# A change to a kernel

A Trainium2 kernel in raw Bass. Each change is traced through the code before it is run; then its result is given, and at the end why.

## The inputs

From the reference program:

~~~python
D_MODEL = 1024
BATCH = 1
SEQ = 256
DEPTH = 2
N_MIXERS = 2
MIX_WIDTH = D_MODEL
MEM_TOKENS = 256
MEM_HEADS = 4
MEM_WIDTH = MIX_WIDTH // 4
MEM_HEAD_DIM = MEM_WIDTH // MEM_HEADS
MAIN_WIDTH = MIX_WIDTH - MEM_WIDTH
ML_HEADS = 4
ML_HEAD_DIM = MAIN_WIDTH // ML_HEADS
ML_CHUNK = 64
CONV_WIDTH = 4
MLA_HEADS = 6
MLA_NOPE = 128
MLA_ROPE = 64
MLA_QK = MLA_NOPE + MLA_ROPE
MLA_V = MAIN_WIDTH // MLA_HEADS
Q_LORA = 384
KV_LORA = 128
ROPE_THETA = 10000.0
Q_BLOCK = 128
D_FF = 3584
N_EXPERTS = 8
TOP_K = 2
EPS = 1e-6
ML_IN = 4 * MAIN_WIDTH + 2 * ML_HEADS + MEM_WIDTH
MLA_IN = Q_LORA + KV_LORA + MLA_ROPE + MEM_WIDTH
kernel_name = "hybrid_mlstm_mla_memory_moe"
_drawn_inputs = setup_inputs
def setup_inputs(seed: int = 0) -> dict:
    key = jax.random.key(seed)
    ks = iter(jax.random.split(key, 48))
    f32 = jnp.float32
    nrm = lambda shape, fan_in: jax.random.normal(next(ks), shape, f32) * fan_in ** -0.5
    gain = lambda n: 1.0 + 0.02 * jax.random.normal(next(ks), (n,), f32)
    x = jax.random.normal(next(ks), (BATCH, SEQ, D_MODEL), f32)
    mem = jax.random.normal(next(ks), (BATCH, MEM_TOKENS, D_MODEL), f32)
    offset = jax.random.randint(next(ks), (BATCH, 1), 0, 1024, dtype=jnp.int32)
    positions = offset + jnp.arange(SEQ, dtype=jnp.int32)[None, :]
    return {
        "x": x, "mem": mem, "positions": positions,
        "mem_norm": gain(D_MODEL), "w_mem_kv": nrm((D_MODEL, 2 * MEM_WIDTH), D_MODEL),
        "ln_mix0": gain(D_MODEL), "w_in0": nrm((D_MODEL, ML_IN), D_MODEL),
        "conv_w0": nrm((CONV_WIDTH, 2 * MAIN_WIDTH), CONV_WIDTH),
        "b_i0": 0.1 * jax.random.normal(next(ks), (ML_HEADS,), f32),
        "b_f0": 3.0 + 0.1 * jax.random.normal(next(ks), (ML_HEADS,), f32),
        "h_norm0": gain(ML_HEAD_DIM), "mq_norm0": gain(MEM_HEAD_DIM), "mk_norm0": gain(MEM_HEAD_DIM),
        "w_out0": nrm((MIX_WIDTH, D_MODEL), MIX_WIDTH),
        "ln_ffn0": gain(D_MODEL), "w_gate0": nrm((D_MODEL, D_FF), D_MODEL),
        "w_up0": nrm((D_MODEL, D_FF), D_MODEL), "w_down0": nrm((D_FF, D_MODEL), D_FF),
        "ln_mix1": gain(D_MODEL), "w_in1": nrm((D_MODEL, MLA_IN), D_MODEL),
        "cq_norm1": gain(Q_LORA), "ckv_norm1": gain(KV_LORA),
        "w_uq1": nrm((Q_LORA, MLA_HEADS * MLA_QK), Q_LORA),
        "w_ukv1": nrm((KV_LORA, MLA_HEADS * (MLA_NOPE + MLA_V)), KV_LORA),
        "q_norm1": gain(MLA_QK), "k_norm1": gain(MLA_QK),
        "mq_norm1": gain(MEM_HEAD_DIM), "mk_norm1": gain(MEM_HEAD_DIM),
        "w_out1": nrm((MIX_WIDTH, D_MODEL), MIX_WIDTH),
        "ln_ffn1": gain(D_MODEL), "w_router1": nrm((D_MODEL, N_EXPERTS), D_MODEL),
        "we_gate1": nrm((N_EXPERTS, D_MODEL, D_FF), D_MODEL),
        "we_up1": nrm((N_EXPERTS, D_MODEL, D_FF), D_MODEL),
        "we_down1": nrm((N_EXPERTS, D_FF, D_MODEL), D_FF),
    }
def setup_inputs(seed=0):
    import zlib
    import numpy as np
    out = dict(_drawn_inputs(seed))
    spreads = {}
    factors = {'mem_norm': 3.296,
     'b_i0': 64.0,
     'mq_norm0': 8.0,
     'mk_norm0': 4.388,
     'ln_mix1': 3.004,
     'cq_norm1': 4.691,
     'ckv_norm1': 3.122,
     'q_norm1': 2.763,
     'k_norm1': 4.873,
     'mq_norm1': 8.0,
     'mk_norm1': 8.0,
     'ln_ffn1': 4.959}
    for name, (base, spread) in spreads.items():
        noise = np.random.default_rng([zlib.crc32(name.encode()), seed]).standard_normal(out[name].shape)
        drawn = base * np.exp(spread * noise) if base else spread * noise
        out[name] = __import__('jax').numpy.asarray(drawn.astype(out[name].dtype))
    for name, factor in factors.items():
        out[name] = (out[name] * factor).astype(out[name].dtype)
    return out
~~~

## The kernel

This version passes the check below. Parts that the changes do not touch are left out, as marked.

~~~python
from contextlib import ExitStack
import concourse.bass as bass
from concourse import mybir
F32 = mybir.dt.float32
F32R = mybir.dt.float32r
I32 = mybir.dt.int32
ALU = mybir.AluOpType
ACT = mybir.ActivationFunctionType
AX = mybir.AxisListType.X
P = 128
EPS = 1e-6
ROPE_THETA = 10000.0
# ... lines 13 to 31 left out
):
    _, S, D = x.shape
    TB = S // P
    KD = D // P
    MH = 4
    MEMW = w_mem_kv.shape[1] // 2
    MD = MEMW // MH
    MAIN = D - MEMW
# ... lines 40 to 44 left out
    NOPE = 128
    ROPE = MD
    HALF = ROPE // 2
    QKD = q_norm1.shape[0]
    AH = w_uq1.shape[1] // QKD
    VD = MAIN // AH
    QL = w_uq1.shape[0]
# ... lines 52 to 59 left out
    with ExitStack() as ctx:
        sem_of = {}
        def sem(name):
            if name not in sem_of:
                sem_of[name] = ctx.enter_context(nc.semaphore(name))
            return sem_of[name]
        def sb(name, shape, dt=F32, scope=ctx):
            return scope.enter_context(nc.sbuf_tensor(name, shape, dt))
        B = [ctx.enter_context(nc.psum_tensor(f"bank{i}", [P, 512], F32)) for i in range(8)]
# ... lines 69 to 74 left out
        xr = sb("xr", [P, TB, D])
        ident = sb("ident", [P, P])
        ones = sb("ones", [P, P])
        upto = sb("upto", [P, 2, P])
        before = sb("before", [P, P])
# ... lines 80 to 87 left out
        qrope_bc = sb("qrope_bc", [P, ROPE])
# ... lines 89 to 91 left out
        w_router = sb("w_router", [P, KD, NE])
        wr_hi = sb("wr_hi", [P, KD, NE], F32R)
# ... lines 94 to 99 stand in the diff
        small = sb("small", [P, 64])
        msmall = sb("msmall", [P, 4, TB * MH])
# ... lines 102 to 107 left out
        G = {name: a for name, (a, _) in rows.items()}
# ... lines 109 to 111 left out
        with part:
# ... lines 113 to 117 left out
            og = sb("og", [P, TB, MAIN], scope=part)
# ... lines 119 to 121 left out
            late = sb("late", [P, D], scope=part)
            headsel = sb("headsel", [LH, LH, P], scope=part)
        part = ExitStack()
        with part:
            c1 = sb("c1", [P, TB, QL + P], scope=part)
            c2 = sb("c2", [P, TB, ROPE + MEMW], scope=part)
            qS = sb("qS", [P, TB, AH, QKD], scope=part)
            kS = sb("kS", [P, TB, AH, NOPE], scope=part)
            vS = sb("vS", [P, TB, AH, VD], scope=part)
            rotq = sb("rotq", [P, TB, AH, ROPE], scope=part)
            rotk = sb("rotk", [P, TB, AH, ROPE], scope=part)
            kr = sb("kr", [P, 4, TB, ROPE], scope=part)
            scr = sb("scr", [P, AH, 384], scope=part)
            qT = sb("qT", [P, AH, S], scope=part)
            kT = sb("kT", [P, AH, S], scope=part)
            qrT = sb("qrT", [P, AH // 2, S], scope=part)
            krT = sb("krT", [P, AH // 2, S], scope=part)
# ... lines 139 to 162 left out
        flat3 = lambda t: t.rearrange("p a b -> p (a b)")
        pT = flat(qS[:, :, :, :]).rearrange("p (h c) -> p h c", h=AH)
        mem_rows = (flat3(decay[:, :, :])[:, 0:D], late[:, :])
        kmTs_0, kmTs_1 = km[:, :, :], c1[:, 0, :].rearrange("p (a s) -> p a s", a=2)
        pm = lambda t, hd: flat3(xr[:, :, :])[:, (t * MH + hd) * S:(t * MH + hd + 1) * S]
        pmT_0 = lambda hd: flat3(og[:, :, :])[:, hd * 512:(hd + 1) * 512] if hd < 3 else late[:, 0:512]
        pmT_1 = lambda hd: flat3(qT[:, :, :])[:, hd * 512:(hd + 1) * 512] if hd < 3 else flat3(kT[:, :, :])[:, 0:512]
        chunks = []
        def add_chunk(view_shape, src):
            chunks.append((view_shape, src))
            return len(chunks) - 1
        def k_halves(w, c0, n):
# ... lines 175 to 185 left out
        C_FFN = len(chunks)
        FFN_CHUNKS = 6 * NF
        C_IN1 = C_FFN + FFN_CHUNKS
# ... lines 189 to 192 left out
        C_UQ = C_IN1 + len(chunks)
        for t in range(3):
            add_chunk((QL // P, 384), w_uq1.rearrange("(k p) n -> p k n", p=P)[:, :, 384 * t:384 * t + 384])
        C_UKV = C_IN1 + len(chunks)
        for t in range(3):
            add_chunk((2, 256), w_ukv1.rearrange("p (t a n) -> p t a n", t=3, a=2)[:, t])
        C_OUT1 = C_IN1 + len(chunks)
# ... lines 200 to 224 left out
        TILE_OUT0, TILE_IN1, TILE_OUT1 = 5, 7, 15
        tile_bank = lambda t, tb: B[4 + 2 * (t % 2) + tb]
        def copied(t):
            return t + 1 if t <= TILE_OUT0 else t
# ... lines 229 to 318 left out
        def _(pool):
            n = 0
            def step(ins):
                nonlocal n
                n += 1
                ins.then_inc(sem("pool_step"), 1)
# ... lines 325 to 349 left out
            pool.memset(small[:, 0:2], 0.0).then_inc(sem("consts_ready"), 1)
        @block.tensor
# ... lines 352 to 359 stand in the diff
                        for kk in (k, k + 1):
                            last = pe.transpose(B[bank0 + k // 2][:, (kk - k) * S + t * P:(kk - k) * S + (t + 1) * P],
# ... lines 362 to 397 left out
            def proj(parts, n, ready=None, between=None, rows_first=False):
                t = tiles[0]
                tiles[0] += 1
                if t >= 2:
                    pe.wait_ge(sem("tile_evacuated"), copied(t - 2))
                columns(parts, n, [tile_bank(t, tb) for tb in range(TB)], ready, between, rows_first)
# ... lines 404 to 406 left out
                pe.wait_ge(sem("tile_evacuated"), copied(t - 2))
# ... lines 408 to 415 left out
            def full(c, n):
                return [(c, (KD // 2, n), range(0, 4)), (c + 1, (KD // 2, n), range(4, 8))]
# ... lines 418 to 430 left out
                pe.wait_ge(sem("tile_evacuated"), 1)
# ... lines 432 to 482 left out
            def mem_scores(layer, kmTs):
                pe.wait_ge(sem("mem_ops_ready"), layer + 1)
                for hd in range(MH):
                    r = slice(MD * (hd % 2), MD * (hd % 2) + MD)
                    for t in range(TB):
                        last = mm(B[hd][:, t * S:(t + 1) * S], qmT[r, hd // 2, t * P:(t + 1) * P],
                                  kmTs[r, hd // 2, :], True, True)
                    last.then_inc(sem("mem_scores"), 1)
            def mem_turned(layer):
                for hd in range(MH):
                    pe.wait_ge(sem("mem_probs"), MH * layer + hd + 1)
                    for t in range(TB):
                        for mb in range(2):
                            last = pe.transpose(B[hd][:, (t * 2 + mb) * P:(t * 2 + mb + 1) * P],
                                                pm(t, hd)[:, mb * P:(mb + 1) * P], ident[:, :])
                    last.then_inc(sem("mem_pT_psum"), 1)
            def mem_sums(layer, pmT):
                for hd in range(MH):
                    pe.wait_ge(sem("mem_pT"), MH * layer + hd + 1)
                    for t in range(TB):
                        for mb in range(2):
                            last = mm(B[0][:, (t * MH + hd) * MD:(t * MH + hd + 1) * MD],
                                      pmT(hd)[:, (t * 2 + mb) * P:(t * 2 + mb + 1) * P],
                                      vm[:, mb, hd * MD:(hd + 1) * MD], mb == 0, mb == 1)
                last.then_inc(sem("mem_out_psum"), 1)
            def head_blocks(hd):
                b = QB * (hd // 2)
# ... lines 510 to 512 left out
            def head_scores():
                pe.wait_ge(sem("mem_added"), 1)
# ... lines 515 to 522 left out
            def head_sums():
                for hd in range(LH):
                    pe.wait_ge(sem("mweights_ready"), hd + 1)
                    bank = B[hd]
                    mm(bank[:, 0:LD + 1], decay[:, hd, 0:P], vA[:, 0, hd, 0:LD + 1], True, True)
                    mm(bank[:, S:S + LD + 1], decay[:, hd, P:S], vA[:, 0, hd, 0:LD + 1], True, False)
                    mm(bank[:, S:S + LD + 1], decay[:, hd, S:S + P], vA[:, 1, hd, 0:LD + 1], False, True).then_inc(
                        sem("mnum_psum"), 1)
# ... lines 531 to 537 left out
            pe.wait_ge(sem("tile_evacuated"), 3)
# ... lines 539 to 587 left out
            for t in range(TB):
                for half in range(2):
                    for j in range(4):
# ... lines 591 to 594 left out
                        if (t, half) == (TB - 1, 1):
# ... lines 596 to 606 stand in the diff
            pe.wait_ge(sem("tile_evacuated"), copied(TILE_IN1 + 1))
            for pair in range(2):
                for t in range(TB):
                    last = pe.transpose(B[2][:, pair * S + t * P:pair * S + (t + 1) * P],
# ... lines 611 to 631 stand in the diff
                        last = pe.transpose(B[b0 + j // 2][:, (j % 2) * S + t * P:(j % 2) * S + (t + 1) * P],
# ... lines 633 to 650 stand in the diff
                    q, k = slice(t * P, (t + 1) * P), slice(0, (t + 1) * P)
# ... lines 652 to 677 stand in the diff
                    pe.wait_ge(sem("xT_ready"), 26 + k // 2 + 1)
# ... lines 679 to 786 left out
        def _(act):
            steps = [0]
            def step(ins):
                steps[0] += 1
                ins.then_inc(sem("act_step"), 1)
            def settle():
                act.wait_ge(sem("act_step"), steps[0])
# ... lines 794 to 801 left out
            def splits_to(p):
                while done[0] <= p:
                    split_high(done[0], shape_of(done[0] // 2))
                    done[0] += 1
# ... lines 806 to 815 left out
                            act.wait_ge(sem("rows_added"), rows_added[0])
                        r = slice(half * 512, (half + 1) * 512)
                        sumsq(h[:, t, r], 2 * t + half, xr[:, t, r]).then_inc(sem("sumsq_ready"), 1)
# ... lines 819 to 835 left out
                sumsq(mem_rows[t], t, flat3(xT_hi[:, :, :])[:, t * D:(t + 1) * D]).then_inc(sem("sumsq_ready"), 1)
            for t in range(TB):
                act.wait_ge(sem("x_here"), 16 * TB)
                sumsq(h[:, t, :], TB + t, xr[:, t, :]).then_inc(sem("sumsq_ready"), 1)
# ... lines 840 to 854 left out
            ins.then_inc(sem("tile_evacuated"), 1)
            def qk_out(t):
# ... lines 857 to 863 left out
                for q in range(QB):
                    b = QB * t + q
                    w = (TAPS - 1) * QKB + b
                    ins = act.activation(qkT[:, b, :], B[2 * (t % 2) + q // 2][:, (q % 2) * S:(q % 2 + 1) * S], ACT.Copy,
                                         scale=convw[:, w:w + 1])
# ... lines 869 to 877 left out
            act.activation(gr[:, 5, :], gr[:, 5, :], ACT.Exp, scale=-1.0).then_inc(sem("gate_rows_ready"), 1)
            splits_to(2 * C_QK + 11)
            act.wait_ge(sem("kmT_psum"), 1)
            act.activation(kmT[:, :, :].rearrange("p a s -> p (a s)"), B[4][:, :], ACT.Copy).then_inc(sem("kmT_ready"), 1)
            qk_out(1)
            splits_to(2 * C_QK + 15)
            for hd in range(LH):
                act.wait_ge(sem("decay_exp"), hd + 1)
                act.activation(decay[:, hd, :], decay[:, hd, :], ACT.Exp, scale=-1.0).then_inc(sem("decay_ready"), 1)
# ... lines 887 to 890 left out
            def mem_exps(layer):
                act.wait_ge(sem("mem_bias"), layer + 1)
                for hd in range(MH):
                    for t in range(TB):
                        c = t * MH + hd
                        ins = act.activation(pm(t, hd), B[hd][:, t * S:(t + 1) * S], ACT.Exp,
                                             bias=msmall[:, 1, c:c + 1], scale=msmall[:, 0, c:c + 1],
                                             accum_out=msmall[:, 2, c:c + 1])
                    ins.then_inc(sem("mem_probs"), 1)
            def mem_turned(layer, pmT):
                for hd in range(MH):
                    act.wait_ge(sem("mem_pT_psum"), MH * layer + hd + 1)
                    act.activation(pmT(hd), B[hd][:, :], ACT.Copy).then_inc(sem("mem_pT"), 1)
            def values_out(t):
                whole(C_V + 2 * t + 2)
                for tb in range(TB):
                    ins = act.activation(vA[:, tb, 2 * t:2 * t + 2, 0:LD],
                                         tile_bank(1 + t, tb)[:, 0:384].rearrange("p (h d) -> p h d", h=2), ACT.Copy)
                ins.then_inc(sem("tile_evacuated"), 1)
            def gates_out(t):
# ... lines 911 to 913 left out
                ins.then_inc(sem("tile_evacuated"), 1)
# ... lines 915 to 939 left out
            act.activation(sin[:, :, :], angle[:, 2, :, :], ACT.Sin).then_inc(sem("rope_ready"), 1)
            act.activation(cos[:, :, :], angle[:, 3, :, :], ACT.Sin).then_inc(sem("rope_ready"), 1)
            splits_to(2 * C_FFN + 3)
            norm_rows(("tile_evacuated", (copied(TILE_OUT0),) * TB))
# ... lines 944 to 951 left out
            def high_act(c, more, n):
                act.wait_ge(sem("act_done"), n + 1)
                act.wait_ge(piece_used, 2 * (c + more))
                act.activation(aT_hi[:, :, :].rearrange("p q s -> p (q s)"), act_f[:, :], ACT.Copy).then_inc(
# ... lines 956 to 978 left out
            norm_rows(("half_added", (1, 2)))
            splits_to(2 * C_IN1 + 3)
# ... lines 981 to 1036 stand in the diff
                    c = t * AH + hd
                    part_s = scr[:, hd, 0:P] if t == 0 else scr[:, hd, P:P + S]
                    ins = act.activation(part_s, part_s, ACT.Exp, bias=small[:, 12 + c:13 + c], scale=small[:, c:c + 1],
                                         accum_out=small[:, 24 + c:25 + c])
# ... lines 1041 to 1052 stand in the diff
            act.activation(rt[:, 8, :, 0:1], rt[:, 7, :, 0:1], ACT.Exp).then_inc(sem("top_exp"), 1)
            def gathered(u):
                for b in range(2):
                    act.wait_ge(sem("gather_psum"), 2 * u + b + 1)
                    for kk in range(4):
                        k = 4 * b + kk
                        ins = act.activation(xT_hi[:, k, 0:P], B[b][:, kk * P:(kk + 1) * P], ACT.Copy,
                                             scale=gains[:, G["ffn1"] + k:G["ffn1"] + k + 1])
# ... lines 1061 to 1066 left out
            def e_high(n):
                act.wait_ge(sem("eaT_psum"), n + 1)
                act.activation(aT_hi[:, :, 0:P], B[2][:, :].rearrange("p (q s) -> p q s", q=FB), ACT.Copy).then_inc(
                    sem("eaT_hi"), 1)
            def unit(u, last=False):
# ... lines 1072 to 1079 left out
                act.activation(gslot[:, :], B[3][:, S:S + 1], ACT.Copy).then_inc(sem("turned"), 1)
# ... lines 1081 to 1118 left out
        def _(dve):
            steps = [0]
            def step(ins):
                steps[0] += 1
                ins.then_inc(sem("dve_step"), 1)
            def settle():
                dve.wait_ge(sem("dve_step"), steps[0])
            def chain(ins):
                step(ins)
                settle()
# ... lines 1129 to 1134 left out
            def splits_to(p):
                while done[0] <= p:
                    split_low(done[0], shape_of(done[0] // 2))
                    done[0] += 1
            def variance(n, width, c0=0):
                chain(dve.tensor_scalar(stat[:, 1, c0:c0 + n], stat[:, 0, c0:c0 + n], 1.0 / width, EPS, ALU.mult, ALU.add))
            def rsqrt(n, c0=0):
                v, t, r = stat[:, 1, c0:c0 + n], stat[:, 2, c0:c0 + n], stat[:, 4, c0:c0 + n]
                chain(dve.tensor_scalar(t.bitcast(I32), v.bitcast(I32), 1, None, ALU.logical_shift_right))
                chain(dve.tensor_scalar(r.bitcast(I32), t.bitcast(I32), -1.0, RSQRT_BITS, ALU.mult, ALU.add))
                for i in range(3):
                    chain(dve.tensor_tensor(t, r, r, ALU.mult))
                    chain(dve.scalar_tensor_tensor(out=t, in0=t, scalar=0.25 ** i, in1=v, op0=ALU.mult, op1=ALU.mult))
                    chain(dve.scalar_tensor_tensor(out=r, in0=t, scalar=-3.0, in1=r, op0=ALU.add, op1=ALU.mult))
                chain(dve.tensor_scalar(r, r, -0.125, None, ALU.mult))
# ... lines 1150 to 1152 left out
                dve.wait_ge(sem("sumsq_ready"), sums[0])
# ... lines 1154 to 1158 left out
                        sem("rows_normed"), 1)
# ... lines 1160 to 1170 left out
                dve.wait_ge(sem("sumsq_ready"), TB * (n + 1))
# ... lines 1172 to 1176 left out
                        sem("rows_normed"), 1)
# ... lines 1178 to 1188 left out
            def head_sums(src, dst, scratch):
                chain(dve.tensor_tensor(scratch, src, src, ALU.mult))
                chain(dve.tensor_reduce(dst, scratch, AX, ALU.add))
            kmv = km[:, :, :].rearrange("p t (h d) -> p (t h) d", h=MH)
            head_sums(kmv, stat[:, 0, 0:TB * MH], og[:, 0, 0:TB * MEMW].rearrange("p (n d) -> p n d", n=TB * MH))
            dve.wait_ge(sem("tile_evacuated"), 1)
# ... lines 1195 to 1261 left out
            def mem_max(layer):
                for hd in range(MH):
                    dve.wait_ge(sem("mem_scores"), MH * layer + hd + 1)
                    step(dve.tensor_reduce(msmall[:, 3, hd:hd + MH + 1:MH],
                                           B[hd][:, :].rearrange("p (t s) -> p t s", t=TB), AX, ALU.max))
                settle()
                dve.scalar_tensor_tensor(out=msmall[:, 1, :], in0=msmall[:, 3, :], scalar=-1.0, in1=msmall[:, 0, :],
                                         op0=ALU.mult, op1=ALU.mult).then_inc(sem("mem_bias"), 1)
# ... lines 1270 to 1277 left out
                    ALU.mult).then_inc(sem("mem_added"), 1)
# ... lines 1279 to 1293 left out
                dve.wait_ge(sem("tile_evacuated"), 4 + t)
# ... lines 1295 to 1336 left out
            for i, shift in ((2, 0.0), (3, 0.25)):
# ... lines 1338 to 1345 left out
                if shift:
                    chain(dve.tensor_scalar(angle[:, i], angle[:, i], HALF_PI, None, ALU.add))
                chain(dve.tensor_scalar(angle[:, i], angle[:, i], PI_BOUND, -PI_BOUND, ALU.min, ALU.max))
# ... lines 1349 to 1354 stand in the diff
                    if half and tb == 0:
                        first_rows[0] += 1
# ... lines 1357 to 1361 left out
                    if half:
                        ins.then_inc(sem("rows_added"), 1)
                if not half:
                    ins.then_inc(sem("tile_evacuated"), 1)
# ... lines 1366 to 1379 left out
            def low_act(n):
                dve.wait_ge(sem("aT_hi_ready"), n + 1)
                dve.tensor_tensor(aT_lo[:, :, :].rearrange("p q s -> p (q s)"), act_f[:, :],
                                  F(aT_hi[:, :, :]).rearrange("p q s -> p (q s)"), ALU.subtract).then_inc(sem("aT_ready"), 1)
# ... lines 1384 to 1394 left out
            for j in range(4, 8):
                split_low(p0 + j, UP)
# ... lines 1397 to 1402 stand in the diff
            low_act(NF - 1)
            done[0] = 2 * C_IN1
            splits_to(2 * C_IN1 + 1)
            for t in range(TB):
                for half in range(2):
                    if (t, half) == (TB - 1, 1):
                        dve.wait_ge(piece_used, 2 * C_IN1)
                    else:
                        dve.wait_ge(sem("ffn_out"), 2 * t + half + 1)
# ... lines 1412 to 1456 stand in the diff
            def rotate(dst, src, t1, t2, c, s):
                (a, b), (da, db) = halves(src), halves(dst)
                step(dve.tensor_tensor(t1, a, c, ALU.mult))
                chain(dve.tensor_tensor(t2, b, s, ALU.mult))
                chain(dve.tensor_tensor(da, t1, t2, ALU.subtract))
                step(dve.tensor_tensor(t1, b, c, ALU.mult))
# ... lines 1463 to 1492 stand in the diff
            step(dve.tensor_tensor(kv, kv, rk.unsqueeze(2).to_broadcast([P, H12, NOPE]), ALU.mult))
            rkv = rk.rearrange("p (t h) -> p t h", t=TB)
            for t in range(TB):
                step(dve.tensor_tensor(rotk[:, t], kr[:, 2, t, :].unsqueeze(1).to_broadcast([P, AH, ROPE]),
                                       rkv[:, t].unsqueeze(2).to_broadcast([P, AH, ROPE]), ALU.mult))
# ... lines 1498 to 1503 stand in the diff
                chain(dve.tensor_tensor(scr[:, hd, :].rearrange("p (b c) -> p b c", b=3),
# ... lines 1505 to 1507 left out
                chain(dve.tensor_tensor(top[:, 1:2], top[:, 1:2], top[:, 2:3], ALU.max))
# ... lines 1509 to 1514 stand in the diff
            dve.wait_ge(sem("heads_psum"), 1)
# ... lines 1516 to 1525 stand in the diff
            splits_to(2 * (C_OUT1 + 3) + 1)
# ... lines 1527 to 1554 left out
            dve.tensor_tensor(rt[:, 5], rt[:, 1], rt[:, 2], ALU.add).then_inc(sem("routed"), 1)
            settle()
            chain(dve.tensor_tensor(rt[:, 6], rt[:, 4], rt[:, 3], ALU.subtract))
            dve.tensor_reduce(rt[:, 7, :, 0], rt[:, 6], AX, ALU.add).then_inc(sem("top_diff"), 1)
# ... lines 1559 to 1703 left out
~~~

## The check

Each version is built for the chip and then run in the instruction-level simulator with its race detector on. The run must end, and the outputs must be finite and agree with the reference within bounds. A version can fail by a data race, a semaphore race, a deadlock, NaN or inf, wrong values, a read of memory that it has not written, or a refusal by the build. The simulator fills memory that was never written with NaN and refuses most reads of bytes that still belong to an earlier tile.

## Change 1, to the kernel above

~~~diff
--- before.py
+++ after.py
@@ -94,6 +94,7 @@
         wr_lo = sb("wr_lo", [P, KD, NE], F32R)
         cos = sb("cos", [P, TB, HALF])
         sin = sb("sin", [P, TB, HALF])
+        q_cs = sb("q_cs", [P, TB, 2, 2, HALF])
         stat = sb("stat", [P, 5, 40])
         kmT = sb("kmT", [P, 2, S])
         vm = sb("vm", [P, TB, MEMW])
@@ -352,8 +353,10 @@
         def _(pe):
             def mm(o, a, b, start, stop, **kw):
                 return pe.matmul(o, a, b, start=start, stop=stop, skip_group_check=True, **kw)
-            def transpose_rows(src, nk, bank0=0, normed=None):
+            def transpose_rows(src, nk, bank0=0, normed=None, after=None):
                 for t in range(TB):
+                    if after is not None:
+                        pe.wait_ge(sem(after[0]), after[1] + t + 1)
                     if normed is not None:
                         pe.wait_ge(sem("rows_normed"), normed + t + 1)
                     for k in range(0, nk, 2):
@@ -596,11 +599,12 @@
                             last.then_inc(piece_used, 1)
                     if (t, half) != (TB - 1, 1):
                         last.then_inc(sem("ffn_out"), 1)
-            transpose_rows(lambda t, k: xr[:, t, k * P:(k + 1) * P], KD, normed=3 * TB)
+            transpose_rows(lambda t, k: h[:, t, k * P:(k + 1) * P], KD, after=("rows_added", TB))
             proj(full(C_IN1, 512), 512, ready=16)
-            proj(full(C_IN1 + 2, 320), 320)
-            pe.wait_ge(sem("lora_normed"), 1)
-            transpose_rows(lambda t, k: c1[:, t, k * P:(k + 1) * P], 4)
+            def c1_turned():
+                pe.wait_ge(sem("tile_evacuated"), copied(TILE_IN1))
+                transpose_rows(lambda t, k: c1[:, t, k * P:(k + 1) * P], 4)
+            proj(full(C_IN1 + 2, 320), 320, between=c1_turned)
             def uq(t):
                 proj([(C_UQ + t, (3, 384), range(3))], 384, ready=20)
             uq(0)
@@ -611,21 +615,20 @@
                                         c2[:, t, ROPE + pair * P:ROPE + (pair + 1) * P], ident[:, :])
             last.then_inc(sem("qmT_psum"), 1)
             uq(1)
-            mem_scores(1, kmTs_1)
             uq(2)
             for t in range(3):
                 proj_one_k(C_UKV + t, 3)
-            mem_turned(1)
-            mem_sums(1, pmT_1)
+            mem_scores(1, kmTs_1)
             pe.wait_ge(sem("q_ready"), 1)
-            pe.wait_ge(sem("mem_added"), 2)
             pe.wait_ge(sem("tile_evacuated"), copied(TILE_IN1 + 7))
             for b in range(3):
                 for hd in (2 * b, 2 * b + 1):
                     for t in range(TB):
-                        last = pe.transpose(B[b][:, (hd % 2) * S + t * P:(hd % 2) * S + (t + 1) * P],
+                        last = pe.transpose(B[4 + b][:, (hd % 2) * S + t * P:(hd % 2) * S + (t + 1) * P],
                                             qS[:, t, hd, 0:NOPE], ident[:, :])
                 last.then_inc(sem("headsT_psum"), 1)
+            mem_turned(1)
+            mem_sums(1, pmT_1)
             def pairs_turned(src, b0):
                 for j in range(3):
                     for t in range(TB):
@@ -633,18 +636,19 @@
                                             src[:, t, 2 * j:2 * j + 2, :].rearrange("p h d -> p (h d)"), ident[:, :])
                     if j:
                         last.then_inc(sem("headsT_psum"), 1)
-            pairs_turned(rotq, 3)
+            pe.wait_ge(sem("headsT_ready"), 2)
+            pe.wait_ge(sem("mem_added"), 2)
+            pairs_turned(rotq, 4)
             pe.wait_ge(sem("k_ready"), 1)
             for b in range(3):
                 for hd in (2 * b, 2 * b + 1):
                     for t in range(TB):
-                        last = pe.transpose(B[5 + b][:, (hd % 2) * S + t * P:(hd % 2) * S + (t + 1) * P],
+                        last = pe.transpose(B[1 + b][:, (hd % 2) * S + t * P:(hd % 2) * S + (t + 1) * P],
                                             kS[:, t, hd, :], ident[:, :])
                 last.then_inc(sem("headsT_psum"), 1)
-            pe.wait_ge(sem("headsT_ready"), 2)
-            pairs_turned(rotk, 0)
-            pe.wait_ge(sem("headsT_ready"), 10)
-            for hd in range(AH):
+            pe.wait_ge(sem("headsT_ready"), 3)
+            pairs_turned(rotk, 6)
+            def scores(hd):
                 r = slice(ROPE * (hd % 2), ROPE * (hd % 2) + ROPE)
                 for t in range(TB):
                     dst = B[hd][:, 0:P] if t == 0 else B[hd][:, P:P + S]
@@ -652,26 +656,39 @@
                     mm(dst, qT[:, hd, q], kT[:, hd, k], True, False)
                     last = mm(dst, qrT[r, hd // 2, q], krT[r, hd // 2, k], False, True)
                 last.then_inc(sem("scores_psum"), 1)
-            for hd in range(AH):
+            def probs_turned(hd):
                 pe.wait_ge(sem("probs_ready"), hd + 1)
+                if hd >= 4:
+                    pe.wait_ge(sem("pT_ready"), hd - 3)
                 for i in range(3):
-                    last = pe.transpose(B[(6 + hd) % 8][:, i * P:(i + 1) * P], scr[:, hd, i * P:(i + 1) * P], ident[:, :])
+                    last = pe.transpose(B[hd % 4][:, i * P:(i + 1) * P], scr[:, hd, i * P:(i + 1) * P], ident[:, :])
                 last.then_inc(sem("pT_psum"), 1)
-            for hd in range(AH):
+            def values(hd):
                 pe.wait_ge(sem("pT_ready"), hd + 1)
                 for t in range(TB):
-                    bank, col = (B[4 + t], hd * VD) if hd < 4 else (B[6], (t * 2 + hd - 4) * VD)
+                    bank, col = (B[6 + t], hd * VD) if hd < 4 else (B[4], (t * 2 + hd - 4) * VD)
                     if t == 0:
                         last = mm(bank[:, col:col + VD], pT[:, hd, 0:P], vS[:, 0, hd, :], True, True)
                     else:
                         mm(bank[:, col:col + VD], pT[:, hd, P:S], vS[:, 0, hd, :], True, False)
                         last = mm(bank[:, col:col + VD], pT[:, hd, S:S + P], vS[:, 1, hd, :], False, True)
-            last.then_inc(sem("heads_psum"), 1)
-            pe.wait_ge(sem("heads_out"), TB)
-            transpose_rows(lambda t, k: y[:, t, k * P:(k + 1) * P], KD)
+                return last
+            pe.wait_ge(sem("headsT_ready"), 10)
+            for hd in range(3):
+                scores(hd)
+            for hd in range(3, AH):
+                probs_turned(hd - 3)
+                scores(hd)
+                if hd > 3:
+                    values(hd - 4)
+            for hd in range(3, AH):
+                probs_turned(hd)
+                values(hd - 1)
+            values(AH - 1).then_inc(sem("heads_psum"), 1)
+            transpose_rows(lambda t, k: y[:, t, k * P:(k + 1) * P], KD, after=("heads_out", 0))
             for t in range(2):
                 proj(full(C_OUT1 + 2 * t, 512), 512, ready=22, rows_first=t == 1)
-            transpose_rows(lambda t, k: xr[:, t, k * P:(k + 1) * P], KD, normed=4 * TB)
+            transpose_rows(lambda t, k: xr[:, t, k * P:(k + 1) * P], KD, normed=3 * TB)
             wr = (wr_hi, wr_lo)
             for k in range(KD):
                 if k % 2 == 0:
@@ -981,56 +998,79 @@
             high_T(KD, 16, G["mix1"])
             splits_to(2 * C_IN1 + 7)
             act.wait_ge(piece_used, 2 * (C_IN1 + 2))
+            act.wait_ge(sem("mix1_scale"), 1)
             for tb in range(TB):
-                ins = act.activation(c1[:, tb, :], tile_bank(TILE_IN1, tb)[:, :], ACT.Copy)
+                ins = act.activation(c1[:, tb, :], tile_bank(TILE_IN1, tb)[:, :], ACT.Copy,
+                                     scale=stat[:, 4, 36 + tb:37 + tb])
             ins.then_inc(sem("tile_evacuated"), 1)
-            splits_to(2 * (C_UQ + 1) + 1)
+            splits_to(2 * C_UQ + 1)
+            high_T(4, 20, G["cq"])
             act.wait_ge(piece_used, 2 * (C_IN1 + 4))
             for tb in range(TB):
-                ins = act.activation(c2[:, tb, :], tile_bank(TILE_IN1 + 1, tb)[:, 0:320], ACT.Copy)
+                ins = act.activation(c2[:, tb, :], tile_bank(TILE_IN1 + 1, tb)[:, 0:320], ACT.Copy,
+                                     scale=stat[:, 4, 36 + tb:37 + tb])
             ins.then_inc(sem("tile_evacuated"), 1)
-            high_T(4, 20, G["cq"])
-            splits_to(2 * C_UQ + 5)
+            splits_to(2 * C_UQ + 3)
+            H12 = TB * AH
             def uq_out(t):
                 whole(C_UQ + t + 1)
+                act.wait_ge(sem("lora_scale"), 1)
                 for tb in range(TB):
                     ins = act.activation(qS[:, tb, 2 * t:2 * t + 2, :].rearrange("p h d -> p (h d)"),
-                                         tile_bank(TILE_IN1 + 2 + t, tb)[:, 0:384], ACT.Copy)
+                                         tile_bank(TILE_IN1 + 2 + t, tb)[:, 0:384], ACT.Copy,
+                                         scale=stat[:, 4, 24 + tb:25 + tb])
                 ins.then_inc(sem("tile_evacuated"), 1)
+                act.wait_ge(sem("tile_evacuated"), copied(TILE_IN1 + 2 + t))
+                for tb in range(TB):
+                    for hd in (2 * t, 2 * t + 1):
+                        c = tb * AH + hd
+                        act.activation(scr[:, hd, tb * QKD:(tb + 1) * QKD], qS[:, tb, hd, :], ACT.Square,
+                                       accum_out=stat[:, 0, c:c + 1]).then_inc(sem("qk_sumsq"), 1)
             def ukv_out(t):
                 whole(C_UKV + t + 1)
                 for tb in range(TB):
                     src = tile_bank(TILE_IN1 + 5 + t, tb)[:, :].rearrange("p (h d) -> p h d", h=2)
-                    act.activation(kS[:, tb, 2 * t:2 * t + 2, :], src[:, :, 0:NOPE], ACT.Copy)
-                    ins = act.activation(vS[:, tb, 2 * t:2 * t + 2, :], src[:, :, NOPE:], ACT.Copy)
+                    act.activation(kS[:, tb, 2 * t:2 * t + 2, :], src[:, :, 0:NOPE], ACT.Copy,
+                                   scale=stat[:, 4, 26 + tb:27 + tb])
+                    ins = act.activation(vS[:, tb, 2 * t:2 * t + 2, :], src[:, :, NOPE:], ACT.Copy,
+                                         scale=stat[:, 4, 26 + tb:27 + tb])
                 ins.then_inc(sem("tile_evacuated"), 1)
+                act.wait_ge(sem("tile_evacuated"), copied(TILE_IN1 + 5 + t))
+                for tb in range(TB):
+                    for hd in (2 * t, 2 * t + 1):
+                        c = H12 + tb * AH + hd
+                        act.activation(kT[:, hd, tb * P:(tb + 1) * P], kS[:, tb, hd, :], ACT.Square,
+                                       accum_out=stat[:, 0, c:c + 1]).then_inc(sem("qk_sumsq"), 1)
             for t in range(3):
                 uq_out(t)
                 splits_to(2 * (C_UKV + t) + 1)
-            mem_exps(1)
             for t in range(3):
                 ukv_out(t)
+            mem_exps(1)
             mem_turned(1, pmT_1)
             splits_to(2 * C_OUT1 + 5)
             for b in range(3):
                 act.wait_ge(sem("headsT_psum"), b + 1)
-                act.activation(qT[:, 2 * b:2 * b + 2, :].rearrange("p h s -> p (h s)"), B[b][:, :], ACT.Copy,
+                act.activation(qT[:, 2 * b:2 * b + 2, :].rearrange("p h s -> p (h s)"), B[4 + b][:, :], ACT.Copy,
                                scale=small[:, 60:61]).then_inc(sem("headsT_ready"), 1)
+            mem_turned(1, pmT_1)
             def pairs(dst, b0, n):
                 act.wait_ge(sem("headsT_psum"), n + 1)
                 act.activation(dst[:, 0:2, :].rearrange("p h s -> p (h s)"), B[b0][:, :], ACT.Copy).then_inc(
                     sem("headsT_ready"), 1)
                 act.wait_ge(sem("headsT_psum"), n + 2)
                 act.activation(dst[:, 2, :], B[b0 + 1][:, 0:S], ACT.Copy).then_inc(sem("headsT_ready"), 1)
-            pairs(qrT, 3, 3)
+            pairs(qrT, 4, 3)
+            act.wait_ge(sem("qk_sumsq"), 2 * H12)
             for b in range(3):
                 act.wait_ge(sem("headsT_psum"), 5 + b + 1)
-                act.activation(kT[:, 2 * b:2 * b + 2, :].rearrange("p h s -> p (h s)"), B[5 + b][:, :], ACT.Copy).then_inc(
+                act.activation(kT[:, 2 * b:2 * b + 2, :].rearrange("p h s -> p (h s)"), B[1 + b][:, :], ACT.Copy).then_inc(
                     sem("headsT_ready"), 1)
-            pairs(krT, 0, 8)
+            pairs(krT, 6, 8)
+            splits_to(2 * C_OUT1 + 1)
             def probs_turned(hd):
                 act.wait_ge(sem("pT_psum"), hd + 1)
-                act.activation(pT[:, hd, :], B[(6 + hd) % 8][:, 0:384], ACT.Copy).then_inc(sem("pT_ready"), 1)
+                act.activation(pT[:, hd, :], B[hd % 4][:, 0:384], ACT.Copy).then_inc(sem("pT_ready"), 1)
             for hd in range(AH):
                 act.wait_ge(sem("score_bias"), hd + 1)
                 for t in range(TB):
@@ -1041,12 +1081,15 @@
                 ins.then_inc(sem("probs_ready"), 1)
                 if hd:
                     probs_turned(hd - 1)
+                if hd in (1, 3):
+                    splits_to(2 * C_OUT1 + 2 + hd // 2)
             probs_turned(AH - 1)
+            splits_to(2 * C_OUT1 + 5)
             high_T(KD, 22, None)
             splits_to(2 * (C_MOE + 1) + 1)
             norm_rows(("tile_evacuated", (copied(TILE_OUT1),) * TB))
             high_T(KD, 26, G["ffn1"])
-            act.wait_ge(sem("rows_normed"), 10)
+            act.wait_ge(sem("rows_normed"), 8)
             for t in range(TB):
                 act.activation(xr_hi[:, t, :], xr[:, t, :], ACT.Copy).then_inc(sem("xr_hi_ready"), 1)
             act.wait_ge(sem("top_diff"), 1)
@@ -1349,6 +1392,13 @@
             chain(dve.tensor_copy(wr_hi[:, :, :], w_router[:, :, :]))
             dve.tensor_tensor(wr_lo[:, :, :], w_router[:, :, :], F(wr_hi[:, :, :]), ALU.subtract).then_inc(
                 sem("angles_ready"), 1)
+            def rope_tables():
+                dve.wait_ge(sem("rope_ready"), 2)
+                (g0, g1) = (qrope_bc[:, a * HALF:(a + 1) * HALF].unsqueeze(1).to_broadcast([P, TB, HALF]) for a in range(2))
+                step(dve.tensor_tensor(q_cs[:, :, 0, 0, :], cos[:, :, :], g0, ALU.mult))
+                step(dve.tensor_tensor(q_cs[:, :, 0, 1, :], sin[:, :, :], g1, ALU.mult))
+                step(dve.tensor_tensor(q_cs[:, :, 1, 0, :], sin[:, :, :], g0, ALU.mult))
+                chain(dve.tensor_tensor(q_cs[:, :, 1, 1, :], cos[:, :, :], g1, ALU.mult))
             first_rows = [0]
             def add_tile(t, c, half):
                 for tb in range(TB):
@@ -1397,6 +1447,7 @@
             product(C_FFN + 4, 0, 0, first=True)
             for j in range(8, 12):
                 split_low(p0 + j, UP)
+            rope_tables()
             with dve.Fori(0, NF - 2) as i:
                 ffn_body(i, UP)
             ffn_body(NF - 2, DOWN)
@@ -1412,45 +1463,49 @@
                     dve.tensor_tensor(h[:, t, half * 512:(half + 1) * 512], B[4 + 2 * t + half][:, :],
                                       h[:, t, half * 512:(half + 1) * 512], ALU.add).then_inc(
                         sem("rows_added" if half else "half_added"), 1)
-            norm_rows()
+            sums[0] += 2 * TB
             splits_to(2 * C_IN1 + 3)
             low_T(KD, 16, G["mix1"])
+            splits_to(2 * C_IN1 + 5)
+            dve.wait_ge(sem("sumsq_ready"), sums[0])
+            chain(dve.tensor_reduce(stat[:, 3, 36:36 + TB], stat[:, 0, 0:2 * TB].rearrange("p (t a) -> p t a", t=TB), AX,
+                                    ALU.add))
+            chain(dve.tensor_scalar(stat[:, 1, 36:36 + TB], stat[:, 3, 36:36 + TB], 1.0 / D, EPS, ALU.mult, ALU.add))
+            rsqrt(TB, 36)
+            dve.tensor_copy(small[:, 62:63], stat[:, 4, 36:37]).then_inc(sem("mix1_scale"), 1)
             splits_to(2 * C_IN1 + 7)
+            splits_to(2 * C_UQ + 1)
+            low_T(4, 20, G["cq"])
             dve.wait_ge(sem("tile_evacuated"), copied(TILE_IN1))
             lora = scr[:, 0:4, :].rearrange("p a b -> p (a b)")[:, 0:TB * 512].rearrange("p (t n) -> p t n", t=TB)
             chain(dve.tensor_tensor(lora, c1[:, :, :], c1[:, :, :], ALU.mult))
-            step(dve.tensor_reduce(stat[:, 0, 0:TB], lora[:, :, 0:QL], AX, ALU.add))
-            chain(dve.tensor_reduce(stat[:, 0, TB:2 * TB], lora[:, :, QL:], AX, ALU.add))
-            variance(TB, QL, 0)
-            variance(TB, P, TB)
-            rsqrt(2 * TB)
-            for t in range(TB):
-                step(dve.tensor_scalar(c1[:, t, 0:QL], c1[:, t, 0:QL], stat[:, 4, t:t + 1], None, ALU.mult))
-                ins = dve.tensor_scalar(c1[:, t, QL:], c1[:, t, QL:], stat[:, 4, TB + t:TB + t + 1], None, ALU.mult)
-                if t == TB - 1:
-                    ins.then_inc(sem("lora_normed"), 1)
+            step(dve.tensor_reduce(stat[:, 0, 24:24 + TB], lora[:, :, 0:QL], AX, ALU.add))
+            chain(dve.tensor_reduce(stat[:, 0, 26:26 + TB], lora[:, :, QL:], AX, ALU.add))
+            variance(TB, QL, 24)
+            variance(TB, P, 26)
+            rsqrt(2 * TB, 24)
+            dve.tensor_copy(small[:, 62:63], stat[:, 4, 24:25]).then_inc(sem("lora_scale"), 1)
             splits_to(2 * C_UQ + 3)
-            low_T(4, 20, G["cq"])
             step(dve.tensor_tensor(small[:, 60:61], gains[:, G_QN:G_QN + 1], gains[:, G_KN:G_KN + 1], ALU.mult))
             step(dve.tensor_tensor(small[:, 61:62], gains[:, G_MQ[1]:G_MQ[1] + 1], gains[:, G_MK[1]:G_MK[1] + 1], ALU.mult))
             dve.wait_ge(sem("tile_evacuated"), copied(TILE_IN1 + 1))
+            mq = vS[:, :, 0:2, :].rearrange("p t h d -> p t (h d)")
             head_sums(c2[:, :, ROPE:].rearrange("p t (h d) -> p t h d", h=MH),
-                      stat[:, 0, 0:8].rearrange("p (t h) -> p t h", t=TB),
-                      flat3(scr[:, :, :])[:, 0:TB * MEMW].rearrange("p (t h d) -> p t h d", t=TB, h=MH))
-            variance(8, MD)
-            rsqrt(8)
-            step(dve.tensor_copy(msmall[:, 0, :], stat[:, 4, 0:8]))
+                      stat[:, 0, 28:36].rearrange("p (t h) -> p t h", t=TB),
+                      mq.rearrange("p t (h d) -> p t h d", h=MH))
+            variance(8, MD, 28)
+            rsqrt(8, 28)
+            step(dve.tensor_copy(msmall[:, 0, :], stat[:, 4, 28:36]))
             dve.wait_ge(sem("qmT_psum"), 2)
             step(dve.tensor_copy(qmT[:, :, :].rearrange("p a s -> p (a s)"), B[2][:, :]))
             settle()
             dve.tensor_scalar(kmTs_1, kmT[:, :, :], small[:, 61:62], float(MD) ** -0.5, ALU.mult, ALU.mult).then_inc(
                 sem("mem_ops_ready"), 1)
             splits_to(2 * C_UQ + 5)
-            dve.wait_ge(sem("rope_ready"), 2)
             k_r = c2[:, :, 0:ROPE]
             step(dve.tensor_tensor(kr[:, 0], k_r, k_r, ALU.mult))
             chain(dve.tensor_tensor(kr[:, 1], k_r, krope_bc[:, :].unsqueeze(1).to_broadcast([P, TB, ROPE]), ALU.mult))
-            step(dve.tensor_reduce(stat[:, 0, 32:34], kr[:, 0], AX, ALU.add))
+            step(dve.tensor_reduce(stat[:, 0, 38:40], kr[:, 0], AX, ALU.add))
             def halves(ap):
                 return (ap[:, :, 0:HALF], ap[:, :, HALF:ROPE]) if len(ap.shape) == 3 else (
                     ap[:, :, :, 0:HALF], ap[:, :, :, HALF:ROPE])
@@ -1463,30 +1518,29 @@
                 chain(dve.tensor_tensor(t2, a, s, ALU.mult))
                 return dve.tensor_tensor(db, t1, t2, ALU.add)
             step(rotate(kr[:, 2], kr[:, 1], kr[:, 3, :, 0:HALF], kr[:, 3, :, HALF:], cos[:, :, :], sin[:, :, :]))
-            splits_to(2 * C_UKV + 3)
-            mem_max(1)
             splits_to(2 * C_UKV + 5)
             dve.wait_ge(sem("tile_evacuated"), copied(TILE_IN1 + 4))
+            dve.wait_ge(sem("qk_sumsq"), TB * AH)
             H12 = TB * AH
-            sq = scr[:, :, :].rearrange("p a b -> p (a b)")
-            qv = qS[:, :, :, :].rearrange("p t h d -> p (t h) d")
             kv = kS[:, :, :, :].rearrange("p t h d -> p (t h) d")
-            head_sums(qv, stat[:, 0, 0:H12], sq[:, 0:H12 * QKD].rearrange("p (h d) -> p h d", h=H12))
-            chain(dve.tensor_tensor(rotq[:, :, :, :].rearrange("p t h d -> p (t h) d"), qv[:, :, NOPE:],
-                                    qrope_bc[:, :].unsqueeze(1).to_broadcast([P, H12, ROPE]), ALU.mult))
-            q0 = sq[:, 0:H12 * ROPE].rearrange("p (t h d) -> p t h d", t=TB, h=AH)
-            chain(dve.tensor_copy(q0, rotq[:, :, :, :]))
-            cb = cos[:, :, :].unsqueeze(2).to_broadcast([P, TB, AH, HALF])
-            sbb = sin[:, :, :].unsqueeze(2).to_broadcast([P, TB, AH, HALF])
-            t1, t2 = (sq[:, (2 + i) * H12 * HALF:(3 + i) * H12 * HALF].rearrange("p (t h d) -> p t h d", t=TB, h=AH)
-                      for i in range(2))
-            rotate(rotq[:, :, :, :], q0, t1, t2, cb, sbb).then_inc(sem("q_ready"), 1)
-            dve.wait_ge(sem("q_ready"), 1)
-            mem_out(1)
+            q2 = scr[:, 0:4, :].rearrange("p a b -> p (a b)")
+            q2 = [q2[:, i * H12 * ROPE:(i + 1) * H12 * ROPE].rearrange("p (t h a d) -> p t h a d", t=TB, h=AH, a=2)
+                  for i in range(2)]
+            for i in range(2):
+                for t in range(TB):
+                    step(dve.tensor_tensor(q2[i][:, t], qS[:, t, :, NOPE:].rearrange("p h (a d) -> p h a d", a=2),
+                                           q_cs[:, t, i].unsqueeze(1).to_broadcast([P, AH, 2, HALF]), ALU.mult))
+            settle()
+            rq = rotq[:, :, :, :].rearrange("p t h (a d) -> p (t h) a d", a=2)
+            q2 = [v.rearrange("p t h a d -> p (t h) a d") for v in q2]
+            step(dve.tensor_tensor(rq[:, :, 0], q2[0][:, :, 0], q2[0][:, :, 1], ALU.subtract))
+            dve.tensor_tensor(rq[:, :, 1], q2[1][:, :, 0], q2[1][:, :, 1], ALU.add).then_inc(sem("q_ready"), 1)
+            mem_max(1)
             dve.wait_ge(sem("tile_evacuated"), copied(TILE_IN1 + 7))
-            head_sums(kv, stat[:, 0, H12:2 * H12], sq[:, 0:H12 * NOPE].rearrange("p (h d) -> p h d", h=H12))
+            dve.wait_ge(sem("qk_sumsq"), 2 * H12)
             kss = stat[:, 0, H12:2 * H12].rearrange("p (t h) -> p t h", t=TB)
-            chain(dve.tensor_tensor(kss, kss, stat[:, 0, 32:34].unsqueeze(2).to_broadcast([P, TB, AH]), ALU.add))
+            settle()
+            chain(dve.tensor_tensor(kss, kss, stat[:, 0, 38:40].unsqueeze(2).to_broadcast([P, TB, AH]), ALU.add))
             variance(2 * H12, QKD)
             rsqrt(2 * H12)
             rk = stat[:, 4, H12:2 * H12]
@@ -1498,6 +1552,7 @@
             settle()
             dve.tensor_scalar(small[:, 0:H12], stat[:, 4, 0:H12], float(QKD) ** -0.5, None, ALU.mult).then_inc(
                 sem("k_ready"), 1)
+            mem_out(1)
             splits_to(2 * C_OUT1 + 1)
             for hd in range(AH):
                 dve.wait_ge(sem("scores_psum"), hd + 1)
@@ -1509,6 +1564,8 @@
                 dve.scalar_tensor_tensor(out=small[:, 12 + hd:12 + hd + AH + 1:AH], in0=top[:, 0:2], scalar=-1.0,
                                          in1=small[:, hd:hd + AH + 1:AH], op0=ALU.mult, op1=ALU.mult).then_inc(
                     sem("score_bias"), 1)
+                if hd in (1, 3):
+                    splits_to(2 * C_OUT1 + 2 + hd // 2)
             splits_to(2 * C_OUT1 + 5)
             dve.wait_ge(sem("probs_ready"), AH)
             chain(dve.reciprocal(small[:, 36:48], small[:, 24:36]))
@@ -1516,10 +1573,10 @@
             rs = small[:, 36:48].rearrange("p (t h) -> p t h", t=TB)
             for t in range(TB):
                 step(dve.tensor_tensor(y[:, t, 0:4 * VD].rearrange("p (h d) -> p h d", h=4),
-                                       B[4 + t][:, :].rearrange("p (h d) -> p h d", h=4),
+                                       B[6 + t][:, :].rearrange("p (h d) -> p h d", h=4),
                                        rs[:, t, 0:4].unsqueeze(2).to_broadcast([P, 4, VD]), ALU.mult))
                 ins = dve.tensor_tensor(y[:, t, 4 * VD:MAIN].rearrange("p (h d) -> p h d", h=2),
-                                        B[6][:, t * 2 * VD:(t + 1) * 2 * VD].rearrange("p (h d) -> p h d", h=2),
+                                        B[4][:, t * 2 * VD:(t + 1) * 2 * VD].rearrange("p (h d) -> p h d", h=2),
                                         rs[:, t, 4:6].unsqueeze(2).to_broadcast([P, 2, VD]), ALU.mult)
                 ins.then_inc(sem("heads_out"), 1)
             low_T(KD, 22, None)
~~~

### Trace

1. Hunks in order.
 - SBUF: new `q_cs`, [P, TB, 2, 2, HALF].
 - PE `transpose_rows`: new `after` wait.
 - PE layer 1: transposes `h` instead of `xr` on `rows_added`; `c1_turned` runs inside the second IN1 projection; `mem_scores(1)` moves after UKV; q heads go to B[4..6]; `mem_turned(1)` and `mem_sums(1)` follow them; rotq B[4..5], k B[1..3], rotk B[6..7].
 - PE attention: scores, prob transposes (B[hd % 4]) and values (B[6], B[7], B[4]) interleaved; `normed` becomes 3*TB.
 - ACT: scales on evacuations, Square sums into `stat`, `qk_sumsq`, `mem_exps(1)` after `ukv_out`, a `mem_turned(1, pmT_1)` added after the q-head copies, banks renumbered, splits spread.
 - DVE: `rope_tables`, scales at columns 24 to 37, `mq` scratch in `vS`, new rotation of q, `mem_max(1)` and `mem_out(1)` later, banks renumbered.

2. Is `rows_added` counted correctly? The OUT0 second half gives one increment per tb, 2 in all. The FFN end gives two more. PE waits for TB + t + 1 = 3, then 4. Each follows both halves of its own row tile, so this closes.

3. Is `q_cs` written before it is read? `rope_tables` waits `rope_ready` 2, writes the four [P, TB, HALF] quarters (indices 0,0; 0,1; 1,0; 1,1) and ends with `chain`. The readers are later on the same engine. All bytes are covered.

4. Do the `stat` columns collide? With H12 = 12: q sums 0 to 11, k sums 12 to 23, lora 24 to 27, mem 28 to 35, mix1 36 to 37, rope sums 38 to 39, width 40. The row sums in columns 0 to 3 are read by DVE before `mix1_scale`, and ACT writes its q sums after `lora_scale`, which is later. The index ranges close.

5. Does the `vS` scratch meet `ukv_out`? DVE squares into `vS[:, :, 0:2, :]` before `mem_ops_ready`. ACT writes `vS` only after the UKV pieces are consumed. DVE splits the UKV pieces, numbered from 2 * (C_UQ + 3), only after that point of its program, and its `head_sums` is chained. The helper bodies that carry the piece waits are left out; the visible order supports a close.

6. Does the new order of PE, ACT and DVE cycle? PE reaches `mem_scores(1)` after UKV, with `mem_ops_ready` given earlier. DVE gives `q_ready` on 12 `qk_sumsq` from ACT, then runs `mem_max(1)`, which waits for `mem_scores` 5 to 8. ACT's `mem_exps(1)` waits `mem_bias` 2. PE next waits `q_ready` and the UKV evacuations, transposes q, then waits `mem_probs` 5 to 8. None of these needs a later PE step. No cycle shows.

7. ACT after `ukv_out` needs its exact printed text, context lines included: `mem_exps(1)`, `mem_turned(1, pmT_1)`, `splits_to(2 * C_OUT1 + 5)`, the loop of q-head copies into `qT`, and then the added `mem_turned(1, pmT_1)`. The first call is an unmodified context line, so it stays, and the second is new. ACT therefore runs it twice.

8. First call by hand. hd = 0 waits `mem_pT_psum` 5, copies B[0] to `pmT_1(0)` and raises `mem_pT` to 5. hd = 3 raises it to 8. By definition `pmT_1(hd)` for hd < 3 is `flat3(qT)[:, hd * 512:(hd + 1) * 512]`. `qT` holds AH * S = 6 * 256 = 1536 columns, so these three slices are all of `qT`, and hd = 3 takes `kT` columns 0 to 511.

9. Who reads those bytes? PE `mem_sums(1, pmT_1)` waits `mem_pT` 5 to 8, reads them as the stationary operand and signals `mem_out_psum` only after the last matmul.

10. What holds ACT's next write to `qT`? The loop waits `headsT_psum` b + 1, that is 1, 2, 3. On PE those increments now stand before `mem_turned(1)` and `mem_sums(1)`, so all three are met before ACT's first `mem_turned` can proceed. The copy for b = 0 writes `qT[:, 0:2, :]`, columns 0 to 511, exactly `pmT_1(0)`. b = 1 and b = 2 cover `pmT_1(1)` and `pmT_1(2)`.

11. Could the split between them order it? `splits_to(2 * C_OUT1 + 5)` can depend on the arrival of weights and on `piece_used`. Every piece PE consumes before this is UKV or earlier, and the next it consumes are OUT1, far later. No piece increment stands inside or just after `mem_sums(1)`. In the old order PE waited `mem_added` 2 before transposing q, so `headsT_psum` 1 implied the sums were finished. That wait has moved to after the q transposes, ahead of `pairs_turned(rotq, 4)`. Nothing orders PE's reads of `qT` with ACT's writes.

12. The second `mem_turned`: its waits for 5 to 8 are already met. It copies B[0] while `mem_sums(1)` may write B[0] or DVE's `mem_out(1)` may read what PE put there, and no wait separates ACT from PE. The Trainium skill's PSUM page says that two engines on one bank and quadrant at once raise a collision error and that the chip does not arbitrate. B[1..3] are also rewritten by the k transposes, gated by `k_ready` and `mem_added`, neither of which ACT's second copy precedes.

13. The second call also overwrites `qT` with memory probabilities after the q heads were placed there. `scores(hd)` waits `headsT_ready` 10 and would read those bytes, so wrong attention scores would follow whatever the timing.

14. Remaining places. Scores for hd 0 to 5 use B[0..5]. Prob transposes for hd = 4 reuse B[0] after `pT_ready` 1, and their scores were consumed before `probs_ready`. Value sums use B[6], B[7], and B[4] for heads 4 and 5, where the scores of head 4 were consumed by `probs_ready` 5. These close.

15. Ranking. The unordered PE read and ACT write of `qT` comes first and no semaphore excludes it on any schedule; the B[0] to B[3] accesses of the repeated call follow. Wrong scores come later and deadlock is not indicated. The forecast is a data race reported around the layer 1 memory sums.

Verdict before the run: it fails with a data race (chance of passing: 3 in 100).

### Result

The version failed with a data race.

~~~text
RaceCondition: Single-core race (core 0)
WRITE(qT) without proper synchronization with prior op READ(qT) which is PE instruction #2757, but this WRITE is only synchronized with PE instructions through #2756.
Prior Instruction I-2809 :  PE Matmult wait:S[mem_pT]>=5 out=[dt.float32@bank0_set:[[512, 128], [1, 64]]] in=[dt.float32@vm_set:[[512, 128], [1, 64]], dt.float32@qT_set:[[1536, 128], [1, 128]]] start_tensor_calc=True stop_tensor_calc=False tile_size=(128, 128) tile_position=(0, 0) 
Current Instruction I-5655 : ACT Activation wait:S[headsT_psum]>=1 out=[dt.float32@qT_set:[[1536, 128], [1, 512]]] in=[dt.float32@bank4_set:[[512, 128], [1, 512]], 0, dt.float32@small_set+60:[[64, 128], [1, 1]], 0] func=ActivationFunctionType.Copy  update:S[headsT_ready]++1
~~~

## Trying a fix

Steps 10 and 11 found it: the unfinished PE instruction #2757 is I-2809, reading qT after mem_pT 5; ACT's I-5655 overwrites qT after headsT_psum 1. Steps 12 and 13 need one later turn outside qT. kT plus krT fit; the early splits are dropped as well.

~~~diff
--- before.py
+++ after.py
@@ -168,5 +168,5 @@
         pm = lambda t, hd: flat3(xr[:, :, :])[:, (t * MH + hd) * S:(t * MH + hd + 1) * S]
         pmT_0 = lambda hd: flat3(og[:, :, :])[:, hd * 512:(hd + 1) * 512] if hd < 3 else late[:, 0:512]
-        pmT_1 = lambda hd: flat3(qT[:, :, :])[:, hd * 512:(hd + 1) * 512] if hd < 3 else flat3(kT[:, :, :])[:, 0:512]
+        pmT_1 = lambda hd: flat3(kT[:, :, :])[:, hd * 512:(hd + 1) * 512] if hd < 3 else flat3(krT[:, :, :])[:, 0:512]
         chunks = []
         def add_chunk(view_shape, src):
@@ -1048,6 +1048,4 @@
                 ukv_out(t)
             mem_exps(1)
-            mem_turned(1, pmT_1)
-            splits_to(2 * C_OUT1 + 5)
             for b in range(3):
                 act.wait_ge(sem("headsT_psum"), b + 1)
~~~

The q heads keep `qT`, while the single remaining turn fills 1536 columns of `kT` and 512 of the 768 in `krT`. ACT overwrites these only after headsT_psum increments that PE issues after `mem_sums(1)`. The earlier squares into `kT` precede mem_probs, hence mem_pT_psum. Removing the early splits leaves the later calls to make all six OUT1 pieces. Left-out aliases of `krT` or waits in the split helpers remain the risk, as do faults hidden later. Chance of passing: 84 in 100.

The patched version passed the check.

With the new `pmT_1`, `qT` is no longer shared with the turned probabilities, and the pass agrees with that; the patched version was not run on a chip. It cures the fault and keeps the change's order, giving up the early ACT splits, whose removal rests on a guess at left-out waits and was not tested alone. OUT1 has eight pieces, not six: `splits_to(2 * (C_OUT1 + 3) + 1)`. Waiting for `mem_out_psum` 2 before the q-head copies could order them with `pmT_1` left in `qT`, but only if the first `mem_turned(1, pmT_1)` is kept and the second removed; this was not run.

## Why change 1 failed

The Trainium skill's architecture page gives the rule: engines are ordered only by semaphores. Before the change, PE waited for `mem_added` 2 ahead of the q-head transposes, so the first `headsT_psum` increment implied finished sums.

A chip would be harmed too. Whoever wins the race, the repeated `mem_turned` overwrites the q heads in `qT` before the scores (not run).

The trace in hindsight. The forecast of a data race was right. Steps 8 to 11 decided it, and they hold. Step 5 rested partly on left-out helper bodies. The failing run stopped before the repeated copy of steps 12 and 13, so it does not settle them; the patched version has one `mem_turned(1, pmT_1)` call on ACT, writing `kT` and `krT`, so it lacks that fault.

To carry over. When transposes that signal another engine's copy are moved ahead of matmuls, check whether the copy's destination aliases the scratch those matmuls still read, and whether the moved wait was the only order. Also check that a relocated helper call is not left in its old place as well.
